# A change to a kernel

A Trainium2 kernel in raw Bass. Each change is traced through the code before it is run; then its result is given, and at the end why.

## The inputs

From the reference program:

~~~python
D_MODEL = 1024
BATCH = 1
SEQ = 256
DEPTH = 2
N_MIXERS = 2
N_A_LAYERS = (DEPTH + 1) // 2
N_B_LAYERS = DEPTH // 2
Q_BLOCK = 128
SB_HEADS = 16
SB_HEAD_DIM = D_MODEL // SB_HEADS
DSA_HEADS = 16
DSA_LATENT = 128
DSA_V_DIM = D_MODEL // DSA_HEADS
IDX_HEADS = 8
IDX_DIM = 64
TOPK_MAX = 256
DSA_IN = DSA_HEADS * DSA_LATENT + DSA_LATENT + IDX_HEADS * IDX_DIM + IDX_DIM + IDX_HEADS
NUM_BUCKETS = 32
MAX_DISTANCE = 128
FFN_DIM = 2816
CONV_W = 3
RMS_EPS = 1e-6
NEG = -1e30
DEPTH_2 = 1
MIX_WIDTH = D_MODEL
ATTN_HEAD_DIM = 64
ATTN_WIDTH = MIX_WIDTH // 2
ATTN_HEADS = ATTN_WIDTH // ATTN_HEAD_DIM
ATTN_KV_HEADS = ATTN_HEADS // 4
ATTN_KV_WIDTH = ATTN_KV_HEADS * ATTN_HEAD_DIM
WINDOW = 128
ATTN_BLOCK = 128
HGRN_KEY_DIM = 128
HGRN_WIDTH = MIX_WIDTH - ATTN_WIDTH
HGRN_HEADS = HGRN_WIDTH // HGRN_KEY_DIM
HGRN_VAL_DIM = HGRN_WIDTH // HGRN_HEADS
HGRN_KEY_WIDTH = HGRN_HEADS * HGRN_KEY_DIM
CHUNK = 64
IN_COLS = sum(IN_SPLITS)
CONV_WIDTH = 3
N_MOD = 6
EPS = 1e-6
def setup_inputs(seed=0):
    out = dict(first_inputs(seed))
    for name, value in second_inputs(seed + 1).items():
        if name != "x":
            out[name + "_2"] = value
    return out
def setup_inputs(seed=0):
    import zlib
    import numpy as np
    out = dict(_drawn_inputs(seed))
    spreads = {}
    factors = {'ada_b': 3.166,
     'norm_mix': 2.838,
     'dsa_q_norm': 8.0,
     'dsa_k_norm': 8.0,
     'ffn_conv_b': 8.0,
     'mix_norm_g_2': 4.412,
     'b_in_2': 4.715,
     'attn_sinks_2': 64.0,
     'attn_out_g_2': 27.07,
     'hgrn_lb_logits_2': 8.0,
     'hgrn_out_g_2': 8.0,
     'ffn_norm_g_2': 3.934,
     'conv_b_2': 22.126}
    for name, (base, spread) in spreads.items():
        noise = np.random.default_rng([zlib.crc32(name.encode()), seed]).standard_normal(out[name].shape)
        drawn = base * np.exp(spread * noise) if base else spread * noise
        out[name] = __import__('jax').numpy.asarray(drawn.astype(out[name].dtype))
    for name, factor in factors.items():
        out[name] = (out[name] * factor).astype(out[name].dtype)
    return out
~~~

## The kernel

This version passes the check below. Parts that the changes do not touch are left out, as marked.

~~~python
from collections import namedtuple
from contextlib import ExitStack
import numpy as np
import concourse.bass as bass
from concourse import mybir
F32 = mybir.dt.float32
BF16 = mybir.dt.bfloat16
I32 = mybir.dt.int32
ACT = mybir.ActivationFunctionType
ALU = mybir.AluOpType
AXX = mybir.AxisListType.X
T = 256
# ... lines 13 to 67 left out
def build(nc, A, out):
    es = ExitStack()
    with es:
# ... lines 71 to 87 left out
        k_sq = sb("k_sq", [P, T])
        rstd = sb("rstd", [P, T])
        ada_acc = sb("ada_acc", [P, NMOD * D])
        mod = sb("mod", [P, 2, NMOD * KC])
        gain = sb("gain", [P, 2 * KC])
        ffn_work = sb("ffn_work", [P, 3, 2, T])
        pcol = sb("pcol", [P, A["cols"].shape[1]])
        first_pcol = x_and_columns[:, KC * T:]
        ident = sb("ident", [P, P])
        ident_b = sb("ident_b", [P, P], BF16)
        eps_col = sb("eps_col", [P, 1])
        restart = sb("restart", [P, 2 * 384 + 4])
        ones = restart[:, 2 * 384 + 4 - P:2 * 384 + 4]
        part_sum = sb("part_sum", [P, T])
        q_sum = part_sum[:, 0:P]
        cc = sb("cc", [P, 4])
        scratch = sb("scratch", [P, 6400])
        att_work = scratch[:, 0:3072].rearrange("p (h n) -> p h n", h=8)
        qT, kT, vtok = (scratch[:, 3072 + x * 2 * T:3072 + (x + 1) * 2 * T].rearrange("p (m t) -> p m t", m=2) for x in range(3))
        qh = scratch[:, 4608:5632].rearrange("p (b e t) -> p b e t", b=2, e=2)
        vtoks = scratch[:, 4096:4096 + 8 * T].rearrange("p (i m t) -> p i m t", i=4, m=2)
        isc, work = scratch[:, 5632:6016], scratch[:, 6016:6400]
        w_sum = [scratch[:, b * 3072:(b + 1) * 3072].rearrange("p (s k n) -> p s k n", s=3, k=HALF) for b in range(2)]
        x_sum = oT.rearrange("p c t -> p (c t)").rearrange("p (s k n) -> p s k n", s=4, k=HALF)
        esp, prob = att_work[:, 0:4, :], att_work[:, 4:8, :]
        wi_rows = sb("wi_rows", [P, T])
        uv_w = sb("uv_w", [P, H, 64])
        rel_cols = sb("rel_cols", [H, NBUCKET])
        rel_dist = sb("rel_dist", [H, NDIST])
        cond = ada_acc[:, 0:D]
        bias1 = ada_acc[:, 0:H * T].rearrange("p (h n) -> p h n", h=H)
        bias0 = sb("bias0", [P, H, P])
        causal = bias0.rearrange("p h n -> p (h n)")[:, 0:384]
        fm = sb("fm", [P, 6, T])
        kn = sb("kn", [P, T])
        gqk = sb("gqk", [P, 1])
        vals = ada_acc[:, H * T:H * T + 2 * D].rearrange("p (t n) -> p t n", t=2)
        wi_tok = sb("wi_tok", [P, 2, IH])
        f_bias = sb("f_bias", [P, 2])
        top8 = sb("top8", [P, 2, 8])
        qrs = sb("qrs", [P, 2, 2, 2])
        nmax = sb("nmax", [P, 2, 2, 2])
        psum_p = sb("psum_p", [P, 2, 2, 2])
        band_b = sb("band_b", [P, 384], BF16)
        sinks = sb("sinks", [P, AH])
        kb = sb("kb", [P, 2])
        vi_bias = sb("vi_bias", [P, P + HH * P])
        sink_e = sb("sink_e", [P, 2, 2, 2])
        hq, hf, hg, hgi, hk, hb = (ada_acc[:, n * D:(n + 1) * D] for n in range(6))
        sq_flat = xg.rearrange("p c t -> p (c t)")
        raw = fm[:, 0:4, :].rearrange("p (o m) t -> p o m t", o=2)
        bias0_flat = bias0.rearrange("p h n -> p (h n)")
        decay = (hf, bias0_flat[:, 0:D], bias0_flat[:, D:2 * D])
        decayed = ada_slot
        fm_flat = fm.rearrange("p c t -> p (c t)")
        score, cross = fm_flat[:, 0:D], fm_flat[:, D:D + HH * P]
        lb = sb("lb", [P, HH])
        omlb = sb("omlb", [P, HH])
        same_b = sb("same_b", [P, 5, P], BF16)
        near_mid = part_sum
        final_g = ada_slot[0]
        ss = sb("ss", [P, 2, 4])
        rtok = sb("rtok", [P, 2])
        cg, cv, sg = ffn_work[:, 0, :, :], ffn_work[:, 1, :, :], ffn_work[:, 2, :, :]
        attn_sq = ffn_work.rearrange("p a b t -> p (a b t)")[:, 0:4 * T].rearrange("p (c t) -> p c t", c=4)
        relu = ffn_work.rearrange("p a b t -> p (a b t)").rearrange("p (m e n) -> p m e n", m=2, e=2)
        act = sb("act", [P, 2, T])
        ffn_flat = ffn_work.rearrange("p a b t -> p (a b t)")
        oT_half, act_flat = oT[:, HALF:KC, :].rearrange("p c t -> p (c t)"), act.rearrange("p b t -> p (b t)")
        def quarter_block(ap, n):
            return ap[:, n * 512:(n + 1) * 512].rearrange("p (k c) -> p k c", k=HALF)
        block_x = [quarter_block(xg.rearrange("p c t -> p (c t)"), n) for n in range(4)]
        block_w = [[quarter_block(scratch[:, 4608:6144], n) for n in range(3)],
                   [quarter_block(ffn_flat, n) for n in range(3)],
                   [quarter_block(oT_half, 0), quarter_block(oT_half, 1), quarter_block(act_flat, 0)]]
        block_out_rows = [scratch[:, 4608:5632], ffn_flat[:, 0:1024], oT_half]
        PAIRS = FJ // 2
        acts = ada_acc[:, 0:FJ * T].rearrange("p (i x t) -> p i x t", i=PAIRS, x=2)
        slots_flat = slots.rearrange("p s k n -> p (s k n)")
        first_w = slots_flat[:, 0:5 * KC * SLAB].rearrange("p (k s n) -> p k s n", k=KC, s=5)
# ... lines 168 to 176 stand in the diff
        down_w = [x.rearrange("p (i x m c) -> p i x m c", i=PAIRS, x=2, m=2) for x in DOWN_AT]
        t_at = (fm.rearrange("p c t -> p (c t)"), bias0.rearrange("p h n -> p (h n)"), xg.rearrange("p c t -> p (c t)"),
                ada_slots_flat[:, D + FJ * SLAB:])
        t_sum = [x[:, 0:PAIRS * P].rearrange("p (i t) -> p i t", i=PAIRS) for x in t_at]
        s_sum = [scratch[:, lo:lo + PAIRS * P].rearrange("p (i c) -> p i c", i=PAIRS) for lo in (0, PAIRS * P, 3072)]
        LAST_SETS = ((0, 1), (3, 4), (2, 5))
        PRODUCT_BANKS = (1, 0, 2, 3)
        PS = es.enter_context(nc.psum_tensor("PS", [P, 8, 512], F32))
        PS_blocks = PS.rearrange("p b (q t) -> p (b q) t", t=P)
        Place = namedtuple("Place", "u out_bank side_bank stem_bank order z")
        OUT_AT = ({21: 0, 22: 1, 11: 2, 12: 3}, {11: 0, 12: 1, 21: 2, 22: 3})
        FIFTHS = (k_sq[:, 0:P], k_sq[:, P:2 * P], kn[:, 0:P])
        def place_of(l, p):
            if l < 2:
                return Place(2 + p % 2, 4 + 2 * (p % 2), 5, 7, OUT_AT[p % 2], FIFTHS[p % 2])
            u = 1 + p % 3
            return Place(u, 2 * u, 2 * u + 1, 0, OUT_AT[0], FIFTHS[p % 3])
        def query_rows(p):
            if p in Q_SEVEN:
                return q_work[:, p % 2 * 512:p % 2 * 512 + 512].rearrange("p (e t) -> p e t", e=2)
            return qh[:, p % 2, :, :]
        def block_out(at, x, n=1):
            return PS[:, at.out_bank, at.order[x] * P:(at.order[x] + n) * P]
        def stem(at):
            return PS[:, at.stem_bank, 0:P]
        def top_right(at):
            return PS[:, at.side_bank, 0:P]
        def fifth(at):
            return PS[:, at.side_bank, P:2 * P]
        unit_full = [sem(f"unit_full{u}") for u in range(4)]
        unit_read = [sem(f"unit_read{u}") for u in range(4)]
        slot_loaded = [sem(f"slot_loaded{s}", 16) for s in range(NSLOT)]
        slot_used = [sem(f"slot_used{s}") for s in range(NSLOT)]
        ada_loaded = [sem(f"ada_loaded{k}", 16) for k in range(KC)]
        ada_used = [sem(f"ada_used{k}") for k in range(KC)]
        c_loaded = sem("c_loaded", 16)
        x_loaded = [sem(f"x_loaded{h}", 16) for h in range(2)]
        first_loaded = [sem(f"first_loaded{k}", 16) for k in range(KC)]
        ones_ready = sem("ones_ready")
        cond_ready = sem("cond_ready")
        c2_loaded = sem("c2_loaded", 16)
        cond2_ready = sem("cond2_ready")
        early_squares = sem("early_squares")
        query_full = sem("query_full")
        query_read = sem("query_read")
        key_full = sem("key_full")
        key_read = sem("key_read")
        value_full = sem("value_full")
        value_read = sem("value_read")
        mix_full = sem("mix_full")
        mix_read = sem("mix_read")
        columns_ready = sem("columns_ready")
        pool_step = sem("pool_step")
        ident_ready = sem("ident_ready")
        consts_ready = sem("consts_ready")
        sq_ready = sem("sq_ready")
        xg_ready = sem("xg_ready")
        part_ready = sem("part_ready")
        stat_full = sem("stat_full")
        rstd_ready = sem("rstd_ready")
        gain_ready = sem("gain_ready")
        down_part = sem("down_part")
        x_part_ready = sem("x_part_ready")
        scaled_ready = sem("scaled_ready")
        h_ready = sem("h_ready")
        dve_step = sem("dve_step")
        act_step = sem("act_step")
        conv_ready = sem("conv_ready")
        silu_ready = sem("silu_ready")
        act_ready = [sem(f"act_ready{b}") for b in range(2)]
        act_used = [sem(f"act_used{b}") for b in range(2)]
        log_ready = [sem(f"log_weight{m}") for m in range(2)]
        weight_ready = [sem(f"weight_ready{m}") for m in range(2)]
        e_ready = [sem(f"log1p_ready{m}") for m in range(2)]
        small_loaded = sem("small_loaded", 16)
        rel_loaded = sem("rel_loaded", 16)
        rel_ready = sem("rel_ready")
        rel_stored = sem("rel_stored", 16)
        bias_loaded = sem("bias_loaded", 16)
        lat_ready = sem("lat_ready")
# ... lines 257 to 305 left out
        rows_squared = sem("rows_squared")
# ... lines 307 to 540 left out
        def _(pe):
# ... lines 542 to 777 left out
            def first_products(c, part):
                x, bank = hT[:, c, :], FIRST_BANKS[part]
                for b in range(2):
# ... lines 781 to 786 left out
                    if part == 0 and b == 0 and c in (2, 4, 5, 7):
                        last.then_inc(slot_used[(2, 4, 5, 7).index(c)], 1)
# ... lines 789 to 893 left out
            project(3, 4, 1, hT).then_inc(unit_full[1], 1)
            def values(tt, frees=None):
                fill(0)
                for g in range(2):
                    last = mm(PS[:, g, :], fm[:, 0, tt * P:(tt + 1) * P], uv_w[:, 8 * g:8 * g + 8, :], start=True, stop=True)
                    if g == 0 and frees is not None:
                        last.then_inc(slot_used[frees], 1)
                last.then_inc(unit_full[0], 1)
            def index(pair):
                u = 1 + 2 * (pair % 2)
                fill(u)
                for t_lo, t_hi, k_hi, at in ((0, P, P, 0), (P, T, T, P)):
                    for e in range(2):
                        lo = 64 * e
                        last = mm(PS[:, 2 * u + e, at:at + k_hi], fm[lo:lo + 64, 1 + pair, t_lo:t_hi],
                                  fm[lo:lo + 64, 5, 0:k_hi], start=at == 0, stop=True, skip_group_check=True)
                last.then_inc(unit_full[u], 1)
            pe.wait_ge(kw_ready, 1)
            fill(3)
            for tt in range(2):
                last = pe.transpose(PS[:, 6, tt * IH:(tt + 1) * IH], wi_rows[64:64 + IH, tt * P:(tt + 1) * P],
                                    ident[64:64 + IH, 64:64 + IH])
            last.then_inc(unit_full[3], 1)
            arrived(5)
            fill(2)
            project(4, 5, 0, hT, first_frees=4)
            index(0)
            index(1)
            project(5, 5, 1, hT).then_inc(unit_full[2], 1)
            pe.wait_ge(lat_ready, 1)
            values(0, frees=5)
            pe.wait_ge(k_squared, 1)
            fill(2)
            mm(PS[:, 4, 0:T], ones[:, :], k_sq[:, :], start=True, stop=True).then_inc(unit_full[2], 1)
            index(2)
            index(3)
            def seven(s, u, sums, x, x_made, frees=None, by_token=False):
                w, flat = slot[s], PS[:, 2 * u:2 * u + 2, :].rearrange("p b n -> p (b n)")
                b11, b21, b22 = hT[:, 0:HALF, 0:P], hT[:, HALF:KC, 0:P], hT[:, HALF:KC, P:T]
                def product(r, a, b, frees=None):
                    for k in range(HALF):
                        lhs, rhs = (b[:, k, :], a[:, k, :]) if by_token else (a[:, k, :], b[:, k, :])
                        last = mm(flat[:, r * P:(r + 1) * P], lhs, rhs, start=k == 0, stop=k == HALF - 1, skip_group_check=True)
                        if k == 0 and frees is not None:
                            last.then_inc(slot_used[frees], 1)
                    return last
                arrived(s)
                fill(u)
                product(0, w[:, 0:HALF, 0:P], b11, frees=frees)
                product(1, w[:, HALF:KC, 0:P], b21)
                pe.wait_ge(block_x_ready, x_made)
                pe.wait_ge(block_w_ready, bk("block_w_ready").next())
                product(2, sums[1], x[1])
                product(3, sums[0], x[0]).then_inc(block_half, 1)
                product(4, w[:, 0:HALF, P:2 * P], x[2])
                product(5, sums[2], b22)
                product(6, w[:, HALF:KC, P:2 * P], x[3]).then_inc(unit_full[u], 1)
            def project_q(p):
                u = 3 if p == 1 else 0
                if p in Q_SEVEN:
                    seven(Q_SLOT[p], 0, q_block_w[p], q_block_x, 1, frees=Q_SLOT[p - 1])
                    return
                s = Q_SLOT[p]
                arrived(s)
                fill(u)
                project(2 * u, s, 0, hT, first_frees=Q_SLOT[p - 1] if p else None)
                project(2 * u + 1, s, 1, hT).then_inc(unit_full[u], 1)
            def scores(p):
                rows = query_rows(p)
                if p == 0:
                    was_read(0, 1)
                elif p == 1:
                    was_read(3, 1)
                else:
                    was_read(0, 1)
                fill(2)
                for e in range(2):
                    mm(PS[:, 4 + e, 0:P], rows[:, e, 0:P], kn[:, 0:P], start=True, stop=True, skip_group_check=True)
                    last = mm(PS[:, 4 + e, P:384], rows[:, e, P:T], kn[:, :], start=False, stop=True, skip_group_check=True)
                last.then_inc(unit_full[2], 1)
            def query_sums(p):
                b = p % 2
                if p in Q_SEVEN:
                    pe.wait_ge(rows_squared, p - 1)
                else:
                    was_read(3 if p == 1 else 0, 0 if p else 1)
                if p >= 2:
                    pe.wait_ge(qrs_ready, p)
                for e in range(2):
                    for tt in range(2):
                        at = 32 * (2 * e + tt)
                        last = mm(PS[at:at + 32, 2 if p == 1 else 3, 0:P], ones[:, 0:32],
                                  sq[:, 2 * b + e, tt * P:(tt + 1) * P], start=True, stop=True, skip_group_check=True)
                last.then_inc(qsum_full, 1)
            def turn_sums(p):
                pe.wait_ge(qsum_ready, p + 1)
                pe.transpose(PS[:, 2 if p == 1 else 3, P:2 * P], q_sum, ident[:, :]).then_inc(qturn_full, 1)
            def turn(p, frees=None):
                b = p % 2
                pe.wait_ge(p_ready, bk("p_ready").next())
                fill(3)
                for e in range(2):
                    for n in range(3):
                        last = pe.transpose(PS[:, 6 + e, n * P:(n + 1) * P], esp[:, 2 * b + e, n * P:(n + 1) * P],
                                            ident[:, :])
                        if frees is not None and e == 0 and n == 0:
                            last.then_inc(slot_used[frees], 1)
                last.then_inc(unit_full[3], 1)
            def mix(p):
                b = p % 2
                fill(1)
                if p == 0:
                    pe.wait_ge(qrs_ready, 2)
                was_read(3)
                for tt, t_lo, p_lo, p_hi in ((0, 0, 0, T), (1, P, T, 384)):
                    for e in range(2):
                        lo = 64 * e
                        last = mm(PS[lo:lo + 64, 2, t_lo:T], vals[:, tt, p * P + lo:p * P + lo + 64],
                                  prob[:, 2 * b + e, p_lo:p_hi], start=tt == 0, stop=tt == 1, skip_group_check=True)
                last.then_inc(unit_full[1], 1)
            project_q(0)
            project_q(1)
            values(1)
            query_sums(0)
            pe.wait_ge(kn_ready, 1)
            scores(0)
            turn_sums(0)
            query_sums(1)
            for p in range(H // 2):
                if p < 6:
                    project_q(p + 2)
                elif p == 6:
                    was_read(1, 1)
                    out_start(1, 0, 5)
                    out_start(1, 1, 5)
                else:
                    was_read(1, 1)
                    out_products(1, 0, (5,))
                    out_products(1, 1, (5,))
                    out_start(1, 2, 5)
                if p < 7:
                    turn_sums(p + 1)
# ... lines 1036 to 1048 stand in the diff
            ffn(1)
            arrived(3)
            mixer_begin()
            pe.wait_ge(band_ready, 1)
            def pair(s, u, frees, by_chunk=False):
                arrived(s)
                fill(u)
                project(2 * u, s, 0, hT, first_frees=frees, by_chunk=by_chunk)
                project(2 * u + 1, s, 1, hT).then_inc(unit_full[u], 1)
            def window_keys(frees):
                arrived(0)
                fill(1)
                project(2, 0, 0, hT, first_frees=frees)
                for tt in range(2):
                    for k in range(KC):
                        last = mm(PS[:, 3, tt * P:(tt + 1) * P], hT[:, k, tt * P:(tt + 1) * P], slot[0][:, k, P:2 * P],
                                  start=k == 0, stop=k == KC - 1)
                last.then_inc(unit_full[1], 1)
            def window_scores(kv, frees):
                for m in range(2):
                    fill(2 + m)
                    for lo_t, hi_t, q_lo, hi_k in ((0, P, 0, P), (P, 384, P, T)):
                        for e in range(2):
                            b, lo = 4 + 2 * m + e, 64 * e
                            last = mm(PS[:, b, lo_t:hi_t], qT[lo:lo + 64, m, q_lo:q_lo + P], kT[lo:lo + 64, kv, 0:hi_k],
                                      start=q_lo == 0, stop=False, skip_group_check=True)
                            if frees is not None:
                                last.then_inc(slot_used[frees], 1)
                                frees = None
                    for e in range(2):
                        last = mm(PS[:, 4 + 2 * m + e, 0:384], ident_b[:, :], band_b[:, :], start=False, stop=True,
                                  skip_group_check=True)
                    last.then_inc(unit_full[2 + m], 1)
            def window_turn(frees):
                for m in range(2):
                    pe.wait_ge(p_ready, bk("p_ready").next())
                    fill(2 + m)
                    for e in range(2):
                        for n in range(3):
                            last = pe.transpose(PS[:, 4 + 2 * m + e, n * P:(n + 1) * P],
                                                esp[:, 2 * m + e, n * P:(n + 1) * P], ident[:, :])
                            if frees is not None:
                                last.then_inc(slot_used[frees], 1)
                                frees = None
                    last.then_inc(unit_full[2 + m], 1)
            def window_mix(kv, u, frees=None):
                was_read(2)
                was_read(3)
                fill(u)
                for m in range(2):
                    for lo_p, hi_p, lo_t, tt in ((0, T, 0, 0), (T, 384, P, 1)):
                        for e in range(2):
                            lo = 64 * e
                            last = mm(PS[lo:lo + 64, 2 * u + m, lo_t:T], vtok[:, tt, kv * 64:kv * 64 + 64],
                                      prob[:, 2 * m + e, lo_p:hi_p], start=tt == 0, stop=tt == 1, skip_group_check=True)
                            if frees is not None:
                                last.then_inc(slot_used[frees], 1)
                                frees = None
                last.then_inc(unit_full[u], 1)
            def level(n, u):
                size = LEVELS[n]
                pe.wait_ge(decayed_ready, n + 1)
                fill(u)
                for h in range(HH):
                    if size == P:
                        last = mm(PS[:, 2 * u, h * P:(h + 1) * P], decayed[n][:, h * T:h * T + P],
                                  decayed[n][:, h * T + P:h * T + T], start=True, stop=True)
                        continue
                    for tt in range(2):
                        lo = h * T + tt * P
                        k, q = (decayed[n], decayed[n] if size else decayed[n + 1])
                        if size == P // 2:
                            last = mm(PS[0:size, 2 * u + tt, h * P + size:(h + 1) * P], k[:, lo:lo + size],
                                      q[:, lo + size:lo + P], start=True, stop=True)
                            continue
                        if size == P // 4:
                            found = PS[0:2 * size, 2 * u + tt, h * P:(h + 1) * P].rearrange("p (b w) -> p b w", w=2 * size)
                            packed = decayed[n][:, :].rearrange("p (s x w) -> p s x w", s=2, w=2 * size)
                            last = mm(found[:, :, size:2 * size], packed[:, 0, 2 * h + tt, :], packed[:, 1, 2 * h + tt, :],
                                      start=True, stop=True)
# ... lines 1129 to 1185 left out
        def _(act_e):
# ... lines 1187 to 1353 left out
            def read_q(p):
                b = p % 2
                u = 3 if p == 1 else 0
                if p in Q_SEVEN:
                    skip(0)
                    act_e.wait_ge(unit_read[0], bk("unit_full0").value())
                    act_e.activation(sq[:, 2 * b:2 * b + 2, :], query_rows(p), ACT.Square, scale=DL ** -0.5)\
                        .then_inc(rows_squared, 1)
# ... lines 1362 to 1398 left out
            for p in range(H // 2):
                if p < 7:
                    query_roots(p + 1)
                if p < 6 and p + 2 not in Q_SEVEN:
                    read_q(p + 2)
                read_p(p)
                if p + 2 in Q_SEVEN:
# ... lines 1406 to 1546 left out
        def _(dve):
# ... lines 1548 to 1937 left out
            def block_w_sums(slab, sums):
                s, landed = block_landed[slab]
                dve.wait_ge(slot_loaded[s], landed)
                w, (s1, s2, s4) = slot[s], sums
                a11, a12, a21, a22 = (w[:, k * HALF:(k + 1) * HALF, m * P:(m + 1) * P] for m in range(2) for k in range(2))
                link(dve.tensor_tensor(s1, a21, a22, ALU.add))
                dve.tensor_tensor(a21, a11, a21, ALU.subtract)
                link(dve.tensor_tensor(s2, s1, a11, ALU.subtract))
                dve.tensor_tensor(s4, a12, s2, ALU.subtract).then_inc(block_w_ready, 1)
# ... lines 1947 to 1984 left out
            block_w_sums(("q", 2), q_block_w[2])
            skip(1)
            full(3)
            dve.tensor_scalar(wi_tok[:, :, :], PS[:, 6, 0:2 * IH].rearrange("p (t h) -> p t h", t=2), float(IH) ** -0.5,
                              None, ALU.mult).then_inc(unit_read[3], 1)
            dve.wait_ge(unit_read[3], bk("unit_full3").value())
            skip(0, 2)
            block_w_sums(("q", 3), q_block_w[3])
            st = bk("dve_step")
            segs = ((0, P), (P, 384))
            dve.wait_ge(causal_ready, 1)
            for pair in range(IH // 2):
                if pair == 2:
                    full(2)
                    dve.tensor_copy(fm[:, 3:5, :], PS[:, 4:6, 0:T]).then_inc(unit_read[2], 1)
                    block_w_sums(("q", 4), q_block_w[4])
                m = pair % 2
                u = 1 + 2 * m
                skip(u)
                dve.wait_ge(unit_read[u], bk(f"unit_full{u}").value())
                for e in range(2):
                    h = 2 * pair + e
                    for tt, (lo, hi) in enumerate(segs):
                        r, w, acc = relu[:, m, e, lo:hi], wi_tok[:, tt, h:h + 1], isc[:, lo:hi]
                        if h:
                            dve.wait_ge(dve_step, st.value(1))
                        dve.scalar_tensor_tensor(acc, r, w, acc if h else causal[:, lo:hi], ALU.mult, ALU.add)\
                            .then_inc(dve_step, 1)
                        st.next()
                dve.wait_ge(dve_step, st.value())
                if pair < 2:
                    dve.memset(top8[:, m, :], 0.0).then_inc(relu_used[m], 1)
            for n in range(TOPK // 8):
                for tt, (lo, hi) in enumerate(segs):
                    left = work if n else isc
                    link(dve.max(top8[:, tt, :], left[:, lo:hi]))
                    link(dve.match_replace(work[:, lo:hi], top8[:, tt, :], left[:, lo:hi], GONE))
                if n == 4:
                    root()
                    dve.scalar_tensor_tensor(kn[:, :], fm[:, 0, :], gqk[:, :], rstd[:, :], ALU.mult, ALU.mult)\
                        .then_inc(kn_ready, 1)
            link(dve.tensor_scalar(work[:, :], work[:, :], -2e38, NEG, ALU.is_gt, ALU.mult))
            def masked(p):
                two = slice(2 * p, 2 * p + 2)
                link(dve.tensor_tensor(bias0[:, two, :], bias1[:, two, P:T],
                                       work[:, 0:P].unsqueeze(1).to_broadcast([P, 2, P]), ALU.add))
                link(dve.tensor_tensor(bias1[:, two, :], bias1[:, two, :],
                                       work[:, P:384].unsqueeze(1).to_broadcast([P, 2, T]), ALU.add))
            def logits(p):
                b = p % 2
                full(2)
                dve.wait_ge(qrs_ready, bk("qrs_ready").next())
                for e in range(2):
                    n = 2 * b + e
                    dve.scalar_tensor_tensor(esp[:, n, 0:P], PS[:, 4 + e, 0:P], qrs[:, b, e, 0:1],
                                             bias0[:, 2 * p + e, :], ALU.mult, ALU.add)
                    ins = dve.scalar_tensor_tensor(esp[:, n, P:384], PS[:, 4 + e, P:384], qrs[:, b, e, 1:2],
                                                   bias1[:, 2 * p + e, :], ALU.mult, ALU.add)
                ins.then_inc(unit_read[2], 1)
                dve.wait_ge(unit_read[2], bk("unit_full2").value())
                for tt, (lo, hi) in enumerate(segs):
                    ins = dve.tensor_reduce(nmax[:, b, tt, :], esp[:, 2 * b:2 * b + 2, lo:hi], AXX, ALU.max)
                link(ins)
                dve.tensor_scalar(nmax[:, b, :, :], nmax[:, b, :, :], -1.0, None, ALU.mult).then_inc(logits_ready, 1)
            def probabilities(p):
                b = p % 2
                dve.wait_ge(exp_ready, bk("exp_ready").next())
                link(dve.reciprocal(psum_p[:, b, :, :], psum_p[:, b, :, :]))
                for e in range(2):
                    for tt, (lo, hi) in enumerate(segs):
                        x = esp[:, 2 * b + e, lo:hi]
                        ins = dve.tensor_scalar(x, x, psum_p[:, b, tt, e:e + 1], None, ALU.mult)
                ins.then_inc(p_ready, 1)
            def read_o(p):
                skip(3)
                full(1)
                dve.tensor_scalar(oT_flat[:, p * T:(p + 1) * T], PS[:, 2, 0:T], 1.0, None, ALU.mult)\
                    .then_inc(unit_read[1], 1)
            skip(0)
            skip(3)
            dve.wait_ge(bias_loaded, 16 * 2 * (P // SKEW))
            masked(0)
            logits(0)
# ... lines 2068 to 2073 stand in the diff
                    skip(0)
                if p < 7:
                    logits(p + 1)
                if p < 6:
                    masked(p + 2)
                read_o(p)
                if p < 7:
                    probabilities(p + 1)
            out_projection(1)
            dve.tensor_tensor(lb[:, :], col("lb0", 0, HH), col("lb1", 0, HH), ALU.subtract).then_inc(lb_diff, 1)
            ffn(1)
            sum_after_ffn()
            norm(0)
            full(0)
            for m in range(2):
                dve.tensor_tensor(hf[:, m * T:(m + 1) * T], PS[:, m, 0:T], rstd[:, :], ALU.mult)
            dve.tensor_tensor(f_bias[:, :], PS[:, 0:2, T:T + 1].rearrange("p m o -> p (m o)"), col("b_in", FH0 // P, 2), ALU.add)\
                .then_inc(unit_read[0], 1)
            dve.wait_ge(unit_read[0], bk("unit_full0").value())
            dve.nop().then_inc(f_raw_ready, 1)
            dve.wait_ge(lb_ready, 1)
            link(dve.tensor_scalar(omlb[:, :], lb[:, :], -1.0, 1.0, ALU.mult, ALU.add))
            hi_t = hgi.rearrange("p (t n) -> p t n", t=2)
            b_at = place["b_in"]
            segs = ((0, P), (P, 384))
            def diff(n):
                size = LEVELS[n]
                if n >= 3:
                    dve.wait_ge(decayed_ready, n - 2)
                if not size:
                    b, e = (x.rearrange("p (n w) -> p n w", w=NEAR) for x in (hb, decay[n % 3]))
                    mid = near_mid[:, 0:D // NEAR].unsqueeze(2)
                    link(dve.tensor_tensor(mid, b[:, :, 0:1], b[:, :, NEAR - 1:NEAR], ALU.add))
                    ins = dve.scalar_tensor_tensor(e, mid.to_broadcast([P, D // NEAR, NEAR]), 0.5, b, ALU.mult, ALU.subtract)
                elif size == P:
                    b, e = (x.rearrange("p (h t) -> p h t", h=HH) for x in (hb, decay[0]))
                    ins = dve.tensor_tensor(e[:, :, 0:P], b[:, :, 0:P], b[:, :, P - 1:P].to_broadcast([P, HH, P]),
                                            ALU.subtract)
                else:
                    b, e = (x.rearrange("p (n w) -> p n w", w=2 * size) for x in (hb, decay[n % 3]))
                    ins = dve.tensor_tensor(e, b, b[:, :, size - 1:size].to_broadcast([P, D // (2 * size), 2 * size]),
                                            ALU.subtract)
                ins.then_inc(diff_ready, 1)
            def decayed_near(n):
                dve.wait_ge(decay_ready, n + 1)
                dve.tensor_tensor(decayed[n][:, :], decayed[n][:, :], hk, ALU.mult)
                dve.tensor_tensor(decayed[n + 1][:, :], decayed[n + 1][:, :], hq, ALU.mult).then_inc(decayed_ready, 1)
            def decayed_halves(n):
                w = 2 * LEVELS[n]
                out_v, k, q, e = (x.rearrange("p (n w) -> p n w", w=w)
                                  for x in (decayed[n][:, :], hk, hq, decay[n % 3]))
                out_k, out_q = out_v[:, :, 0:w // 2], out_v[:, :, w // 2:w]
                if LEVELS[n] == P // 4:
                    out_k, out_q = (decayed[n][:, D // 2 * x:D // 2 * x + D // 2].rearrange("p (n w) -> p n w", w=w // 2)
                                    for x in range(2))
                dve.wait_ge(decay_ready, n + 1)
                dve.tensor_tensor(out_k, k[:, :, 0:w // 2], e[:, :, 0:w // 2], ALU.mult)
                dve.tensor_tensor(out_q, q[:, :, w // 2:w], e[:, :, w // 2:w], ALU.mult)\
                    .then_inc(decayed_ready, 1)
            def window_query(i, buf=None):
                if buf is None:
                    full(0)
                else:
                    rows = block_collect(0, *buf)
                for m in range(2):
                    c = b_at + 2 * i + m
                    src = PS[:, m, 0:T] if buf is None else rows[:, m * T:(m + 1) * T]
                    ins = dve.tensor_scalar(qT[:, m, :], src, pcol[:, c:c + 1], 0.125, ALU.add, ALU.mult)
                if buf is None:
                    ins.then_inc(unit_read[0], 1)
                else:
                    ins.then_inc(query_ready, 1)
            def window_max(i):
                for m in range(2):
                    full(2 + m)
                    sink = sinks[:, i * 4 + 2 * m:i * 4 + 2 * m + 2].unsqueeze(1).to_broadcast([P, 2, 2])
                    for tt, (lo, hi_) in enumerate(segs):
                        ins = dve.tensor_reduce(nmax[:, m, tt, :], PS[:, 4 + 2 * m:6 + 2 * m, lo:hi_], AXX, ALU.max)
                    link(ins)
                    link(dve.tensor_tensor(nmax[:, m, :, :], nmax[:, m, :, :], sink, ALU.max))
# ... lines 2154 to 2214 left out
            block_w_sums(QA0 + SLAB, block_w[0])
            window_query(0)
            block_w_sums(IH0, block_w[1])
            block_w_sums(IH0 + SLAB, block_w[2])
# ... lines 2219 to 2232 left out
            block_w_sums(GH0, block_w[0])
# ... lines 2234 to 2236 left out
            block_w_sums(GH0 + SLAB, block_w[1])
# ... lines 2238 to 2334 left out
~~~

## The check

Each version is built for the chip and then run in the instruction-level simulator with its race detector on. The run must end, and the outputs must be finite and agree with the reference within bounds. A version can fail by a data race, a semaphore race, a deadlock, NaN or inf, wrong values, a read of memory that it has not written, or a refusal by the build. The simulator fills memory that was never written with NaN and refuses most reads of bytes that still belong to an earlier tile.

## Change 1, to the kernel above

~~~diff
--- before.py
+++ after.py
@@ -168,9 +168,9 @@
         c_row = ffn_flat[0:1, 0:D]
         ada_slots_flat = ada_slots.rearrange("p k n -> p (k n)")
         Q_SLOT = (0, 1, 2, 3, 4, 0, 1, 5)
-        Q_SEVEN = (2, 3, 4)
+        Q_SEVEN = (2, 3, 4, 6)
         q_block_x = [quarter_block(ada_slots_flat, n) for n in range(4)]
-        q_block_w = {p: [quarter_block(ada_slots_flat, 4 + 3 * (p - 2) + n) for n in range(3)] for p in Q_SEVEN}
+        q_block_w = {p: [quarter_block(ada_slots_flat, 4 + 3 * ((p - 2) % 4 if p < 6 else 0) + n) for n in range(3)] for p in Q_SEVEN}
         q_work = ada_slots_flat[:, 13 * 512:16 * 512]
         DOWN_AT = (ada_slots_flat[:, D:D + FJ * SLAB], slots_flat[:, 0:FJ * SLAB], slots_flat[:, 3 * KC * SLAB:3 * KC * SLAB + FJ * SLAB],
                    ada_slots_flat[:, D:D + FJ * SLAB])
@@ -1036,13 +1036,13 @@
                 turn(p, frees=Q_SLOT[7] if p == 5 else None)
                 if p < 7:
                     scores(p + 1)
-                    if p < 6:
-                        query_sums(p + 2)
                 else:
                     was_read(1)
                     out_products(1, 0, (6,))
                     out_products(1, 1, (6,))
                 mix(p)
+                if p < 6:
+                    query_sums(p + 2)
             out_products(1, 2, (5, 6))
             was_read(1)
             out_projection(1, started=(7, 7, 7))
@@ -2068,6 +2068,8 @@
             masked(1)
             probabilities(0)
             for p in range(H // 2):
+                if p >= 2 and p + 3 in Q_SEVEN:
+                    block_w_sums(("q", p + 3), q_block_w[p + 3])
                 if p + 2 in Q_SEVEN:
                     block_collect(0, q_work, p % 2 * 512, 1024)
                 elif p < 6:
~~~

### Trace

1. Hunk by hunk.
 - `Q_SEVEN` becomes `(2, 3, 4, 6)`. Pair 6 (weight slot `Q_SLOT[6]` = 1) takes the seven-product path, with rows in `q_work` instead of `qh`.
 - `q_block_w` gains key 6, on `ada_slots_flat`.
 - PE: `query_sums(p + 2)` moves from after `scores(p + 1)` to after `mix(p)`.
 - DVE: `block_w_sums(("q", p + 3), ...)` is added to the head loop under `p >= 2 and p + 3 in Q_SEVEN`.

2. Block indices. For p = 2, 3, 4 the term `(p - 2) % 4` gives 0, 1, 2, so the blocks are 4-6, 7-9 and 10-12, as before. For p = 6 it gives 0, so blocks 4-6 again, columns 2048 to 3584. `q_work` starts at 13 * 512, so the two do not overlap.

3. Does the rewrite of blocks 4-6 hit products of pair 2 still reading them? The added DVE line fires only when p + 3 = 6, that is p = 3; p = 1 would match pair 4 but is held back by `p >= 2`. Pair 2's products are issued by `project_q(2)` at PE p = 0, and their last product increments `unit_full[0]`. DVE runs `block_collect(0, ...)` for pair 2 in its own p = 0. The collector's body is left out, but it must take the products from unit 0 before DVE reaches p = 3. The printed lines raise no conflict here.

4. Order on `block_w_ready`: DVE makes q2, q3, q4, then q6. PE consumes with `bk("block_w_ready").next()` in `seven` for 2, 3, 4, 6. The orders agree. PE needs q6 at `project_q(6)`, p = 4, and DVE makes it at p = 3. The entry `block_landed[("q", 6)]` is built in left-out lines.

5. Could the moved `query_sums` make a cycle with `mix`? At p = 0, `mix(0)` waits `qrs_ready` 2. Those roots come from `query_sums(0)`, `turn_sums(0)`, `query_sums(1)` and `turn_sums(1)`, all issued before it. `query_sums(2)` waits `qrs_ready` 2 also, which `mix(0)` already had. `turn_sums(2)` comes in the next trip, after the moved call. Nothing in the move needs a later PE instruction. `mix` writes bank 2 and the sums go to bank 3; the two TensorE writes are in different banks.

6. The wait in `query_sums` for a pair in `Q_SEVEN` is `pe.wait_ge(rows_squared, p - 1)`. Who increments it? `read_q` on ScalarE, in its `Q_SEVEN` branch: `.then_inc(rows_squared, 1)`, one increment per seven-path pair.
 - Pair 2: first increment, value 1; PE waits 2 - 1 = 1.
 - Pair 3: value 2; PE waits 2.
 - Pair 4: value 3; PE waits 3.
 - Pair 5: not in `Q_SEVEN`, so PE takes the `was_read` branch and the printed squared branch does not run.
 - Pair 6: fourth increment, value 4; PE waits 6 - 1 = 5.

7. Can a fifth increment come from elsewhere? After pair 6 only pair 7 remains, which is outside `Q_SEVEN`. The tail of `read_q` for other pairs is left out. If it also incremented `rows_squared`, pairs 0 and 1 would already give 2 before pair 2, and the waits 1, 2, 3 would no longer protect pairs 2, 3, 4. The old thresholds match exactly one increment per seven-path pair. So the count ends at 4 by every printed line.

8. Follow the hang. At PE p = 4, after `mix(4)`, `query_sums(6)` sits at `rows_squared >= 5`. Everything later on PE, `project_q(7)` and `turn_sums(6)` included, stands behind that wait. ScalarE then lacks the sums of pair 6 for its roots and DVE lacks `qrs_ready` for `logits(6)`. Even an increment for pair 7 would lie behind PE's own `project_q(7)`, issued at p = 5. No engine can advance the semaphore.

9. Remaining place: `DOWN_AT[0]` covers `ada_slots_flat` columns 1024 to 3840, which overlaps blocks 4-6 and part of `q_block_x`, both now read until pair 6. The DMA that loads it and the wait in front of it are left out. If that wait still counts only up to pair 4, a race is possible, but no printed line shows it.

10. Weighing. The block indices, the order of weight sums and the moved call hold up. The threshold `p - 1` against four increments is short by one on every schedule, while the overlap in step 9 is only possible. The forecast is a run that stalls with PE waiting for `rows_squared` 5.

Verdict before the run: it deadlocks (chance of passing: 5 in 100).

### Result

The version deadlocked.

~~~text
DeadlockException: Deadlock detected!
simulate(): machine quiescent with 22 timeline(s) still parked — deadlock:
  core 0 I-2668: parked on SemWait { wait: SyncWait { sync_type: semaphore, id: 246, ant_name: Some("rows_squared"), wait_mode: sem_ge_imm, wait_value: Some(5), wait_reg: None }, receive_overhead_ns: 12 }
  core 0 I-392: parked on SemWait { wait: SyncWait { sync_type: semaphore, id: 119, ant_name: Some("slot_used5"), wait_mode: sem_ge_imm, wait_value: Some(10), wait_reg: None }, receive_overhead_ns: 0 }
  core 0 I-6028: parked on SemWait { wait: SyncWait { sync_type: semaphore, id: 203, ant_name: Some("qsum_full"), wait_mode: sem_ge_imm, wait_value: Some(7), wait_reg: None }, receive_overhead_ns: 8 }
  core 0 I-8014: parked on SemWait { wait: SyncWait { sync_type: semaphore, id: 207, ant_name: Some("exp_ready"), wait_mode: sem_ge_imm, wait_value: Some(6), wait_reg: None }, receive_overhead_ns: 7 }
[cut]
~~~

## Trying a fix

Step 6 found this fault: `rows_squared` is parked at `wait_value` 5, the `p - 1` of `query_sums(6)`, against four increments in `read_q`. `qsum_full` 7 is the sum behind it. A repair can count places in `Q_SEVEN`, so that pair 6 waits for 4.

~~~diff
--- before.py
+++ after.py
@@ -975,5 +975,5 @@
                 b = p % 2
                 if p in Q_SEVEN:
-                    pe.wait_ge(rows_squared, p - 1)
+                    pe.wait_ge(rows_squared, Q_SEVEN.index(p) + 1)
                 else:
                     was_read(3 if p == 1 else 0, 0 if p else 1)
~~~

The thresholds become 1, 2, 3 for pairs 2, 3, 4, as before, and 4 for pair 6, equal to the increments ScalarE makes. The fourth increment needs nothing issued later on PE, so the wait ends. The risk is what the stall hid: `DOWN_AT[0]` overlaps `q_block_x` and blocks 4-6, and the wait before its load is left out. Pair 6 reads them later than pair 4 did, so a race is possible, though a pass is likelier. Chance of passing: 72 in 100.

The patched version passed the check.

The run confirms that the threshold counted by place in `Q_SEVEN` ends the stall, and it shows no race on the areas that `DOWN_AT[0]` overlaps; the patched version was not run on a chip. The patch cures the fault: pair 6 waits for its own squares. It gives up nothing of the change, and the waits of pairs 2, 3 and 4 are as before. The moved `query_sums` was not tested alone.

## Why change 1 failed

On a semaphore that each increment raises by 1, a threshold has to be at least the number of increments made up to the event that it waits for, and it must not exceed the number that can be made while the waiting engine stands at the wait. Here pair 6 needs 4 and only 4 can be made, so 5 is never reached. The rule comes from the code. `p - 1` gave that count only while the members of `Q_SEVEN` ran 2, 3, 4 without a gap; before the change, pair 6 never took this branch. A chip would hang too: the Trainium skill's page on debugging hangs lists an unsatisfiable semaphore wait as a cause of hangs.

The trace in hindsight. Right, by the right cause: steps 6 and 8 decided it, and both hold. One figure in step 9 is false: the end at column 3840 takes `SLAB` as 128, but the slot slices `P:2*P` need at least 256, and the view of `down_w` with `m=2` fits `SLAB` = 256. With `FJ` = 2816 / 128 = 22, `DOWN_AT[0]` then runs from 1024 to 6656, where `q_work` begins, so it covers all of blocks 4-12; the forecast did not rest on that figure. Steps 3, 4 and 9 rested partly on left-out lines (the body of `block_collect`, the making of `block_landed`, the load of `DOWN_AT`); step 7 inferred the single increment from the old thresholds, and the pass with 1, 2, 3, 4 agrees with it. The doubt in step 9 about `DOWN_AT[0]` is settled for the simulator: the patched version keeps the same blocks and passes with the race detector on. The order of `query_sums` after `mix` from step 5 stands there too.

To carry over. When a member is added to a set that selects a code path, recount every semaphore threshold computed from the member's value: `p - 1` equals the number of increments up to pair p only while the members start at 2 and run up to p without a gap. On a semaphore that each increment raises by 1, a threshold above the number of increments already made and still to come is never met, and one below the number that the event needs no longer protects it by itself.
